# A change to a kernel

A Trainium2 kernel in Tile for eight cores. Each change is traced through the code before it is run; then its result is given, and at the end why.

## The inputs

From the reference program:

~~~python
D_MODEL = 1024
BATCH = 1
SEQ = 1024
DEPTH = 1
HEAD_DIM = 64
N_ATTN_HEADS = 8
N_DELTA_HEADS = 8
ATTN_WIDTH = N_ATTN_HEADS * HEAD_DIM
DELTA_WIDTH = N_DELTA_HEADS * HEAD_DIM
MIX_WIDTH = ATTN_WIDTH + DELTA_WIDTH
DILATED_BRANCHES = ((128, 1), (512, 4), (2048, 16))
PAD_UNIT = 2048
N_BUCKETS = 32
MAX_DISTANCE = 2048
CONV_WIDTH = 4
CHUNK = 64
D_FF = (8 * D_MODEL + 3 * 256 - 1) // (3 * 256) * 256
IN_WIDTH = 3 * ATTN_WIDTH + 4 * DELTA_WIDTH + 2 * N_DELTA_HEADS
EPS = 1e-6
NEG_INF = -1e30
kernel_name = 'hybrid_dilated_attn_gated_deltanet_block'
_drawn_inputs = setup_float32
def setup_float32(seed: int = 0) -> dict:
    key = jax.random.key(0)
    ks = jax.random.split(key, 20)
    f32 = jnp.float32
    def nrm(k, shape, scale):
        return jax.random.normal(k, shape, f32) * scale
    dt = jnp.exp(jax.random.uniform(ks[9], (DEPTH, N_DELTA_HEADS), f32,
                                    minval=math.log(1e-3), maxval=math.log(1e-1)))
    return {
        'x': nrm(ks[0], (BATCH, SEQ, D_MODEL), 1.0),
        'c': nrm(ks[1], (BATCH, D_MODEL), 1.0),
        'w_ada': nrm(ks[2], (DEPTH, D_MODEL, 6 * D_MODEL), 0.5 * D_MODEL ** -0.5),
        'b_ada': nrm(ks[3], (DEPTH, 6 * D_MODEL), 0.02),
        'norm_attn_g': 1.0 + nrm(ks[4], (DEPTH, D_MODEL), 0.05),
        'w_in': nrm(ks[5], (DEPTH, D_MODEL, IN_WIDTH), D_MODEL ** -0.5),
        'rel_bias': nrm(ks[6], (N_BUCKETS, N_ATTN_HEADS), 0.5),
        'conv_w': nrm(ks[7], (DEPTH, CONV_WIDTH, 3 * DELTA_WIDTH), CONV_WIDTH ** -0.5),
        'a_log': jnp.log(jax.random.uniform(ks[8], (DEPTH, N_DELTA_HEADS), f32, minval=1.0, maxval=16.0)),
        'dt_bias': dt + jnp.log(-jnp.expm1(-dt)),
        'delta_norm_g': 1.0 + nrm(ks[10], (DEPTH, HEAD_DIM), 0.05),
        'w_out': nrm(ks[11], (DEPTH, MIX_WIDTH, D_MODEL), MIX_WIDTH ** -0.5),
        'norm_ffn_g': 1.0 + nrm(ks[12], (DEPTH, D_MODEL), 0.05),
        'w_gate': nrm(ks[13], (DEPTH, D_MODEL, D_FF), D_MODEL ** -0.5),
        'w_up': nrm(ks[14], (DEPTH, D_MODEL, D_FF), D_MODEL ** -0.5),
        'w_down': nrm(ks[15], (DEPTH, D_FF, D_MODEL), D_FF ** -0.5),
        'final_norm_g': 1.0 + nrm(ks[16], (D_MODEL,), 0.05),
    }
def setup_float32(seed=0):
    import zlib
    import numpy as np
    out = dict(_drawn_inputs(seed))
    spreads = {}
    factors = {'b_ada': 2.762,
     'norm_attn_g': 4.117,
     'rel_bias': 3.551,
     'delta_norm_g': 7.742,
     'norm_ffn_g': 4.118}
    for name, (base, spread) in spreads.items():
        noise = np.random.default_rng([zlib.crc32(name.encode()), seed]).standard_normal(out[name].shape)
        drawn = base * np.exp(spread * noise) if base else spread * noise
        out[name] = __import__('jax').numpy.asarray(drawn.astype(out[name].dtype))
    for name, factor in factors.items():
        out[name] = (out[name] * factor).astype(out[name].dtype)
    return out
def setup_inputs():
    return {k: jnp.asarray(v).astype(jnp.bfloat16) for k, v in setup_float32(0).items()}
~~~

## The kernel

This version passes the check below.

~~~python
import math
import ml_dtypes
import numpy as np
import concourse.bass as bass
from concourse import mybir
from concourse.libnrt import PhysicalAddress, get_dma_mask_from_physical, logical_to_physical_core_id
BF = mybir.dt.bfloat16
F32 = mybir.dt.float32
ACT = mybir.ActivationFunctionType
OP = mybir.AluOpType
AX = mybir.AxisListType
RG = [list(range(8))]
EPS = 1e-6
LEVELS = (2, 4, 8, 16, 32)
def input_shard_spec():
    return {}
def _consts():
    bf = ml_dtypes.bfloat16
    i = np.arange(128)
    same = (i[:, None] // 64) == (i[None, :] // 64)
    ident = np.eye(128)
    e = (i % 64)[:, None]
    c = np.arange(64)[None, :]
    sgt = ((i[:, None] > i[None, :]) & same).astype(np.float32)
    cols = [ident, sgt, e == c, -1.0 * (e < c), e <= c]
    for b in (1,) + LEVELS:
        cols.append(((c // b) % 2 == 1) & (e // b == c // b - 1))
    cbf = np.concatenate([np.asarray(v, np.float32) for v in cols], axis=1).astype(bf)
    lmat = ((i[:, None] <= i[None, :]) & same).astype(np.float32)
    blk = same.astype(np.float32)
    qsc = np.ones((128, 1), np.float32)
    qsc[:64] = 0.125
    cf = np.concatenate([ident, lmat, sgt, blk, qsc], axis=1).astype(np.float32)
    m = np.arange(1152)
    d = 1023 - m
    dc = np.maximum(d, 0)
    df = np.maximum(dc, 1).astype(np.float32)
    large = 16 + (np.log(df / np.float32(16)) / np.float32(math.log(2048 / 16)) * np.float32(16)).astype(np.int32)
    bucket = np.where(dc < 16, dc, np.minimum(large, 31))
    cnt = ((d >= 0) & (d <= 128)).astype(np.int32)
    cnt = cnt + ((d >= 0) & (d <= 512) & (d % 4 == 0)) + ((d >= 0) & (d % 16 == 0))
    oh = np.zeros((35, 1152), np.float32)
    ok = cnt > 0
    oh[bucket[ok], m[ok]] = 1.0
    lc = np.log(np.maximum(cnt, 1)).astype(np.float32)
    hi = lc.astype(bf).astype(np.float32)
    oh[32] = hi
    oh[33] = lc - hi
    oh[34] = np.where(ok, 0.0, -1e30)
    return cbf, cf, oh.astype(bf)
def kernel(tc, ins, outs):
    nc = tc.nc
    V, S, G, T, SP = nc.vector, nc.scalar, nc.gpsimd, nc.tensor, nc.sync
    cbf_np, cf_np, oh_np = _consts()
    cbf_d = nc.inline_tensor(cbf_np, name="cbfc")
    cf_d = nc.inline_tensor(cf_np, name="cfc")
    oh_d = nc.inline_tensor(oh_np, name="ohc")
    scr = nc.dram_tensor("toep", [128 * 1152], F32)
    pid = SP.partition_id()
    x_d = ins["x"][0]
    wada = ins["w_ada"][0]
    win = ins["w_in"][0]
    def pb(ap, p=128):
        return ap.partition_broadcast(p)
    def dep(a, b):
        tc.add_manual_dep(a.ins, b.ins.name,
                          mybir.DependencyInfo(mybir.DependencyClass.Sync, mybir.DependencyReason.DATA), reason="order")
    def after(a, b):
        tc.add_manual_dep(a.ins, b.ins.name,
                          mybir.DependencyInfo(mybir.DependencyClass.NoSync, mybir.DependencyReason.SCHED_ONLY), reason="order")
    tab = {"pre": None, "ops": []}
    def table(setname):
        p = S.preload_act_table_set(setname) if setname else S.preload_act_table(ACT.Silu)
        for o in tab["ops"]:
            after(p, o)
        tab["pre"], tab["ops"] = p, []
    def act(out, in_, f, ph=None, **kw):
        i = S.activation(out, in_, f, **kw)
        t_ = ph or tab
        after(i, t_["pre"])
        t_["ops"].append(i)
        return i
    with (
        tc.sbuf_pool(name="wgt", bufs=1) as wp,
        tc.psum_pool(name="ps", bufs=1) as pp,
    ):
        def bank(dt=F32, nm="bk", tag="b"):
            return pp.tile([128, 512 if dt == F32 else 1024], dt, name=nm, tag=tag, bufs=3 if tag == "b" else 2)
        def abank(dt=F32, nm="ab", tag="s", bufs=2):
            return pp.tile([128, 512 if dt == F32 else 1024], dt, name=nm, tag=tag, bufs=bufs)
        table(None)
        cbf = wp.tile([128, cbf_np.shape[1]], BF, name="cbf")
        cf = wp.tile([128, cf_np.shape[1]], F32, name="cf")
        ba1 = wp.tile([1, 768], BF, name="ba1")
        hsc = wp.tile([128, 2], BF, name="hsc")
        ngb = wp.tile([128, 64], BF, name="ngb")
        modg = wp.tile([128, 8, 4], F32, name="modg")
        gcol = wp.tile([128, 24], F32, name="gcol")
        ysend = wp.tile([128, 1024], BF, name="ysend")
        xown = wp.tile([128, 1024], BF, name="xown")
        g2b = wp.tile([128, 1024], F32, name="g2b")
        wout = wp.tile([128, 8, 1024], BF, name="wout")
        wgt_gu = wp.tile([128, 2, 8, 1792], BF, name="wgt_gu")
        bb_cm = tc.sbuf_pool(name="bb", bufs=1)
        bp0 = bb_cm.__enter__()
        bq_cm = tc.sbuf_pool(name="bq", bufs=1)
        bp = bq = bq_cm.__enter__()
        ph_cm = tc.sbuf_pool(name="ph", bufs=1)
        ph = ph_cm.__enter__()
        hT = ph.tile([128, 8, 1024], BF, name="hT")
        wi = ph.tile([128, 8, 450], BF, name="wi")
        wa1 = ph.tile([128, 8, 512], BF, name="wa1", tag="wa", bufs=1)[:, :, 0:256]
        crow = ph.tile([24, 128], BF, name="crow")
        cw = ph.tile([12, 128], BF, name="cw")
        oh = ph.tile([35, 1152], BF, name="oh")
        rbc = ph.tile([35, 1], BF, name="rbc")
        V.memset(rbc[:], 1.0)
        S.dma_start(out=crow[0:8, :], in_=ins["c"][0].rearrange("(a b) -> a b", b=128))
        S.dma_start(out=cbf[:, 0:128], in_=cbf_d[:, 0:128])
        S.dma_start(out=crow[8:16, :], in_=ins["norm_attn_g"][0].rearrange("(a b) -> a b", b=128))
        S.dma_start(out=crow[16:24, :], in_=ins["norm_ffn_g"][0].rearrange("(a b) -> a b", b=128))
        SP.dma_start(out=wa1, in_=wada[:, bass.ds(pid * 256, 256)].rearrange("(t p) c -> p t c", p=128))
        SP.dma_start(out=ba1[:, 0:256], in_=ins["b_ada"][0:1, bass.ds(pid * 256, 256)])
        xr = []
        def load_x(t):
            xt = ph.tile([128, 1024], BF, name="xt", tag="xt", bufs=8)
            xr.append(xt)
            return SP.dma_start(out=xt[:], in_=x_d[128 * t:128 * t + 128, :])
        for t in range(4):
            load_x(t)
        late = []
        segs = [(0, 0), (64, 1536), (128, 512), (192, 2048), (256, 2560), (320, 1024), (384, 3072)]
        for dst, src in segs:
            late.append(SP.dma_start(out=wi[:, :, dst:dst + 64],
                                     in_=win[:, bass.ds(pid * 64 + src, 64)].rearrange("(t p) c -> p t c", p=128)))
        for dst, src in ((448, 3584), (449, 3592)):
            late.append(SP.dma_start(out=wi[:, :, dst:dst + 1],
                                     in_=win[:, bass.ds(pid + src, 1)].rearrange("(t p) c -> p t c", p=128)))
        for a in range(3):
            for hcol in (0, 64):
                SP.dma_start(out=cw[4 * a:4 * a + 4, hcol:hcol + 64],
                             in_=ins["conv_w"][0, :, bass.ds(pid * 64 + 512 * a, 64)])
        SP.dma_start(out=rbc[0:32, :], in_=ins["rel_bias"][:, bass.ds(pid, 1)])
        late.append(SP.dma_start(out=oh[:], in_=oh_d[:, :]))
        for t in range(4, 8):
            late.append(load_x(t))
        SP.dma_start(out=cbf[:, 128:], in_=cbf_d[:, 128:])
        SP.dma_start(out=cf[:], in_=cf_d[:, :])
        SP.dma_start(out=hsc[:, 0:1], in_=pb(ins["a_log"][0, bass.ds(pid, 1)]))
        SP.dma_start(out=hsc[:, 1:2], in_=pb(ins["dt_bias"][0, bass.ds(pid, 1)]))
        SP.dma_start(out=ngb[:], in_=pb(ins["delta_norm_g"][0]))
        SP.dma_start(out=ba1[:, 256:768], in_=ins["b_ada"][0:1, bass.ds(pid * 512 + 2048, 512)])
        ident = cbf[:, 0:128]
        sgtb = cbf[:, 128:256]
        i64 = cbf[:, 256:320]
        m_nsu = cbf[:, 320:384]
        m_iu = cbf[:, 384:448]
        def lvl(k):
            return cbf[:, 448 + 64 * k:512 + 64 * k].unsqueeze(1).to_broadcast([128, 8, 64])
        def b8(m):
            return m.unsqueeze(1).to_broadcast([128, 8, 64])
        identf = cf[:, 0:128]
        lmat = cf[:, 128:256]
        sgt = cf[:, 256:384]
        blk = cf[:, 384:512]
        qsc = cf[:, 512:513]
        epsc = wp.tile([128, 1], F32, name="epsc")
        mhalf = wp.tile([128, 1], F32, name="mhalf")
        V.memset(epsc[:], EPS)
        V.memset(mhalf[:], -0.5)
        ones_ms = wp.tile([128, 128], BF, name="ones_ms")
        V.memset(ones_ms[:], 1.0 / 1024)
        onesb = wp.tile([128, 128], BF, name="onesb")
        V.memset(onesb[:], 1.0)
        one1 = wp.tile([1, 1], BF, name="one1")
        V.memset(one1[:], 1.0)
        warm_in = bp0.tile([128, 1027], BF, name="kT")
        kT = warm_in
        V.memset(kT[:, 0:515], 0.0)
        wps = abank(F32, "wps", "t", 1)
        def warm(n, prev):
            for _ in range(n):
                w_ = T.matmul(wps[:], onesb[:], kT[:, 0:512], start=True, stop=True)
                if prev is not None:
                    after(w_, prev)
                prev = w_
            return prev
        wl = warm(4, None)
        pc = bank(BF, "pc", "p")
        pci = T.transpose(pc[:, 0:8], crow[0:8, :], ident[0:8, 0:8])
        after(pci, wl)
        wl = warm(4, pci)
        sc_c = wp.tile([128, 8], BF, name="sc_c")
        act(sc_c[:], pc[:, 0:8], ACT.Silu)
        pc2 = bank(BF, "pc2", "p")
        T.transpose(pc2[:, 0:24], crow[:], ident[0:24, 0:24])
        V.tensor_copy(gcol[:], pc2[:, 0:24])
        def ada(wt, nb, boff, nm):
            pm = bank(F32, "pm", "p")
            for f in range(nb):
                for kt in range(8):
                    mi = T.matmul(pm[:, f:f + 1], wt[:, kt, 128 * f:128 * f + 128], sc_c[:, kt:kt + 1],
                                  start=(kt == 0), stop=False)
                    after(mi, last["c"] if boff else wl)
                mi = T.matmul(pm[:, f:f + 1], ba1[:, boff + 128 * f:boff + 128 * f + 128], one1[:],
                         start=False, stop=True)
            if not boff:
                warm(18, mi)
            mine = wp.tile([128, nb], F32, name="mine_" + nm)
            return mine, (S.copy if boff else V.tensor_copy)(mine[:], pm[:, 0:nb])
        mod1 = wp.tile([128, 8, 2], F32, name="mod1")
        mine1, m1i = ada(wa1, 2, 0, "a")
        for l_ in late:
            dep(l_, m1i)
        with tc.collective(replica_groups=RG, shared_outs=[mod1[:]], sems=1) as cc:
            (r,) = cc.sems
            cc.remote_dma_broadcast_einops(mod1[:], mine1[:], remote_sem=r, repeat="R p f -> S p R f")
            cc.wait_inc(r, 16, acquire=[mod1[:]])
        mod1f = mod1[:].rearrange("p r f -> p (r f)")
        s1 = wp.tile([128, 8], F32, name="s1")
        s1i = V.scalar_tensor_tensor(s1[:], mod1f[:, 8:16], 1.0, gcol[:, 8:16], OP.add, OP.mult)
        sh1 = mod1f[:, 0:8]
        rb128 = ph.tile([35, 128], BF, name="rb128")
        rrow = ph.tile([128, 1152], F32, name="rrow")
        bias = bp0.tile([128, 1024], F32, name="bias")
        def toeplitz():
            after(V.tensor_copy(rb128[:], rbc[:].to_broadcast([35, 128])), last["V"])
            for q in range(3):
                pr = abank(F32, "pr")
                T.matmul(pr[:, 0:384], rb128[:], oh[:, 384 * q:384 * q + 384], start=True, stop=True)
                after(V.tensor_copy(rrow[:, 384 * q:384 * q + 384], pr[:, 0:384]), last["V"])
            SP.dma_start(out=scr[:].rearrange("(p c) -> p c", c=1152), in_=rrow[:])
            SP.dma_start(out=bias[:], in_=scr[127:127 + 128 * 1151].rearrange("(p c) -> p c", c=1151)[:, 0:1024])
        qT = bp0.tile([128, 1027], BF, name="qT")
        vT = bp0.tile([64, 1027], BF, name="vT")
        for t_ in (qT, vT):
            V.memset(t_[:, 0:3], 0.0)
        va = bp0.tile([128, 8, 64], BF, name="va")
        zba = bp0.tile([128, 8, 66], F32, name="zba")
        cwc = bp0.tile([128, 12], F32, name="cwc")
        dg = bp0.tile([128, 12, 64], BF, name="dg")
        xn = [None] * 8
        last = {}
        def x_stats(hh):
            for t in range(4 * hh, 4 * hh + 4):
                ss = ph.tile([128, 1], F32, name="ss", tag="ss", bufs=4)
                if t % 2:
                    junk = bp.tile([128, 1024], F32, name="sb", tag="sb", bufs=2)
                    i = V.tensor_tensor_reduce(junk[:], xr[t][:], xr[t][:], 1.0, 0.0, OP.mult, OP.add, ss[:])
                    e = "V"
                else:
                    junk = ph.tile([128, 1024], BF, name="junk", tag="junk", bufs=1)
                    i = S.activation(junk[:], xr[t][:], ACT.Square, accum_out=ss[:])
                    e = "S"
                if hh:
                    after(i, last[e])
                ms = ph.tile([128, 1], F32, name="ms", tag="ms", bufs=4)
                V.tensor_scalar(ms[:], ss[:], 1.0 / 1024, EPS, OP.mult, OP.add)
                rs = ph.tile([128, 1], F32, name="rs", tag="rs", bufs=4)
                G.tensor_tensor(rs[:], ms[:], mhalf[:], OP.pow)
                V.tensor_scalar(xr[t][:], xr[t][:], rs[:], None, OP.mult)
        def x_tr(hh):
            for dt in range(8):
                pt = abank(BF, "pt") if hh or dt % 3 == 2 else bank(BF, "pt", "bp"[dt % 3])
                for q in range(4):
                    T.transpose(pt[:, 128 * q:128 * q + 128], xr[4 * hh + q][:, 128 * dt:128 * dt + 128], ident)
                dst = hT[:, dt, 512 * hh:512 * hh + 512]
                if dt not in (2, 5, 7):
                    last["V"] = V.tensor_scalar(dst, pt[:, 0:512], s1[:, dt:dt + 1], sh1[:, dt:dt + 1], OP.mult, OP.add)
                else:
                    last["S"] = S.activation(dst, pt[:, 0:512], ACT.Identity, bias=sh1[:, dt:dt + 1], scale=s1[:, dt:dt + 1])
        def proj_z(hh):
            for t in range(4 * hh, 4 * hh + 4, 2):
                pz = bank(F32, "pz", "p")
                for q in range(2):
                    for kt in range(8):
                        T.matmul(pz[:, 130 * q:130 * q + 130], hT[:, kt, 128 * (t + q):128 * (t + q) + 128], wi[:, kt, 320:450],
                                 start=(kt == 0), stop=(kt == 7))
                pzv = pz[:, 0:260].rearrange("p (t c) -> p t c", c=130)
                V.tensor_copy(zba[:, t:t + 2, :], pzv[:, :, 64:130])
                V.tensor_copy(va[:, t:t + 2, :], pzv[:, :, 0:64])
        def proj_t(hh, which):
            cs = slice(512 * hh, 512 * hh + 512)
            ds_ = slice(3 + 512 * hh, 3 + 512 * hh + 512)
            for ti, (dst, off, m) in enumerate(((qT, 0, 128), (kT, 128, 128), (vT, 256, 64))):
                if ti not in which:
                    continue
                pj = bank(F32, "pj", "p")
                for kt in range(8):
                    T.matmul(pj[0:m, :], wi[:, kt, off:off + m], hT[:, kt, cs], start=(kt == 0), stop=(kt == 7))
                if ti == 0:
                    S.activation(dst[:, ds_], pj[:], ACT.Identity, scale=qsc)
                else:
                    V.tensor_copy(dst[0:m, ds_], pj[0:m, :])
        def z_silu(hh):
            act(zba[:, 4 * hh:4 * hh + 4, 0:64], zba[:, 4 * hh:4 * hh + 4, 0:64], ACT.Silu)
        x_stats(0)
        x_tr(0)
        toeplitz()
        proj_t(0, (0, 1))
        x_stats(1)
        x_tr(1)
        pcw = bank(BF, "pcw", "p")
        T.transpose(pcw[:, 0:12], cw[:], ident[0:12, 0:12])
        V.tensor_copy(cwc[:], pcw[:, 0:12])
        for a in range(3):
            lo = 64 if a < 2 else 0
            for tap in range(4):
                j = 4 * a + tap
                V.tensor_scalar(dg[lo:lo + 64, j, :], ident[lo:lo + 64, lo:lo + 64], cwc[lo:lo + 64, j:j + 1], None, OP.mult)
        wa2 = ph.tile([128, 8, 512], BF, name="wa2", tag="wa", bufs=1)
        SP.dma_start(out=wa2[:], in_=wada[:, bass.ds(pid * 512 + 2048, 512)].rearrange("(t p) c -> p t c", p=128))
        SP.dma_start(out=xown[:], in_=x_d[bass.ds(pid * 128, 128), :])
        SP.dma_start(out=wout[0:64], in_=ins["w_out"][0, 0:512, :].rearrange("(r p) c -> p r c", p=64))
        SP.dma_start(out=wout[64:128], in_=ins["w_out"][0, 512:1024, :].rearrange("(r p) c -> p r c", p=64))
        for g in range(7):
            for a, nm in enumerate(("w_gate", "w_up")):
                SP.dma_start(out=wgt_gu[:, a, :, 256 * g:256 * g + 256],
                             in_=ins[nm][0, :, 256 * g:256 * g + 256].rearrange("(t p) c -> p t c", p=128))
        i64b = i64.unsqueeze(1).to_broadcast([128, 4, 64])
        St = bp0.tile([128, 8, 64], BF, name="St")
        Yseq = bp0.tile([128, 8, 2, 64], BF, name="Yseq")
        hscf = bp0.tile([128, 2], F32, name="hscf")
        nea = bp0.tile([128, 1], F32, name="nea")
        def f2(ap):
            return ap.rearrange("p a b -> p (a b)")
        def v3(ap):
            return ap.rearrange("p (a b) -> p a b", b=64)
        def bc(col):
            return col.unsqueeze(2).to_broadcast([128, 4, 64])
        def b4(m):
            return m.unsqueeze(1).to_broadcast([128, 4, 64])
        CH = [(p, h_, slice(64 * h_, 64 * h_ + 64)) for p in range(4) for h_ in range(2)]
        class Half:
            pass
        H = [Half(), Half()]
        gp = []
        def gate_tiles(hh):
            h = H[hh]
            h.dt = lambda nm, n, dt=F32: bp0.tile([128, n], dt, name=f"{nm}{hh}")
            h.beta, h.eg = h.dt("beta", 4), h.dt("eg", 12)
            h.DTs = bp0.tile([128, 4, 64], BF, name=f"DTs{hh}")
            h.DTi = bp0.tile([128, 4, 64], BF, name=f"DTi{hh}")
        def gates(hh):
            h = H[hh]
            gate_tiles(hh)
            ts = slice(4 * hh, 4 * hh + 4)
            if hh == 0:
                V.tensor_copy(hscf[:], hsc[:])
                act(nea[:], hscf[:, 0:1], ACT.Exp)
                V.tensor_scalar(nea[:], nea[:], -1.0, None, OP.mult)
            ua, ex, l1, gg = h.dt("ua", 4), h.dt("ex", 8), h.dt("l1", 4), h.dt("gg", 4)
            V.tensor_scalar(ua[:], zba[:, ts, 65], hscf[:, 1:2], None, OP.add)
            V.tensor_scalar(ex[:, 0:4], zba[:, ts, 64], -1.0, None, OP.mult)
            V.scalar_tensor_tensor(ex[:, 4:8], ua[:], -1.0, ua[:], OP.mult, OP.min)
            act(ex[:], ex[:], ACT.Exp)
            act(l1[:], ex[:, 4:8], ACT.Ln, bias=1.0)
            V.tensor_scalar(h.beta[:], ex[:, 0:4], 1.0, None, OP.add)
            V.reciprocal(h.beta[:], h.beta[:])
            V.scalar_tensor_tensor(l1[:], ua[:], 0.0, l1[:], OP.max, OP.add)
            V.tensor_scalar(gg[:], l1[:], nea[:], None, OP.mult)
            rg = ph.tile([128, 4, 64], F32, name="rg", tag="rg", bufs=1)
            V.tensor_tensor(rg[:], b4(m_iu), bc(gg[:]), OP.mult)
            pg = abank(F32, "pg")
            T.matmul(pg[:, 0:4], lmat, gg[:], start=True, stop=True)
            T.matmul(pg[:, 4:8], sgt, gg[:], start=True, stop=True)
            T.matmul(pg[:, 8:12], blk, gg[:], start=True, stop=True)
            T.matmul(pg[:, 256:512], sgt, f2(rg[:]), start=True, stop=True)
            act(h.eg[:], pg[:, 0:12], ACT.Exp)
            DTb = ph.tile([128, 4, 64], BF, name="DTb", tag="DTb", bufs=1)
            act(f2(DTb[:]), pg[:, 256:512], ACT.Exp)
            G.tensor_tensor(h.DTs[:], DTb[:], b4(m_nsu), OP.mult)
            G.tensor_tensor(h.DTi[:], DTb[:], b4(m_iu), OP.mult)
        def conv(hh, bp, part=""):
            h = H[hh]
            if part != "v":
                h.qkv = bp.tile([128, 3, 4, 64], BF, name=f"qkv{hh}")
            tg = "p" if hh else "b"
            def mm(ps, a, src, off):
                lo = 64 if a < 2 else 0
                for t in range(4):
                    for tap in range(4):
                        c = 512 * hh + 128 * t + tap
                        i = T.matmul(ps[:, off + 64 * t:off + 64 * t + 64], src[lo:lo + 64, c:c + 128],
                                     dg[lo:lo + 64, 4 * a + tap, :], start=(tap == 0), stop=(tap == 3))
                return i
            if part != "v":
                pqk = bank(F32, "pqk", tg)
                mm(pqk, 0, qT, 0)
                last["c"] = mm(pqk, 1, kT, 256)
                act(h.qkv[:, 0:2].rearrange("p a t c -> p (a t c)"), pqk[:], ACT.Silu)
            if part != "qk":
                pv = bank(F32, "pv", tg)
                mm(pv, 2, vT, 0)
                vo = h.qkv[:, 2].rearrange("p t c -> p (t c)")
                if part == "v":
                    ev = bp.tile([128, 256], F32, name="ev")
                    V.tensor_scalar(ev[:], pv[:, 0:256], -40.0, None, OP.max)
                    act(ev[:], ev[:], ACT.Exp, scale=-1.0)
                    act(ev[:], ev[:], ACT.Ln, bias=1.0)
                    act(ev[:], ev[:], ACT.Exp, scale=-1.0)
                    V.tensor_tensor(vo, pv[:, 0:256], ev[:], OP.mult)
                else:
                    act(vo, pv[:, 0:256], ACT.Silu)
        def delta(hh, bp):
            h = H[hh]
            alt = "p" if hh else "b"
            def sm(nm, n=4, dt=F32):
                return bp.tile([128, n], dt, name=f"{nm}_{hh}")
            def t3(nm, w=64, dt=BF, **kw):
                return bp.tile([128, 4, w], dt, name=f"{nm}_{hh}", **kw)
            sq = bq.tile([128, 8, 64], BF, name=f"sq{hh}", tag="sq", bufs=1)
            qk2 = h.qkv[:, 0:2].rearrange("p a t c -> p (a t) c")
            V.tensor_tensor(sq[:], qk2, qk2, OP.mult)
            s2 = bq.tile([128, 8], F32, name=f"s2{hh}")
            V.tensor_reduce(s2[:], sq[:], AX.X, OP.add)
            act(s2[:], s2[:], ACT.Ln, bias=epsc[:])
            rn = bq.tile([128, 8], F32, name=f"rn{hh}")
            act(rn[:], s2[:], ACT.Exp, scale=-0.5)
            qs, ks, vs = h.qkv[:, 0], h.qkv[:, 1], h.qkv[:, 2]
            ck = rn[:, 4:8]
            kk = bp.tile([128, 4, 2, 64], BF, name=f"kk{hh}")
            kbq = bp.tile([128, 4, 2, 64], BF, name=f"kbq{hh}")
            qg, kd, R = t3("qg"), t3("kd"), t3("R", 128)
            ckb, cq, cqg, ckbg, ckd = sm("ckb"), sm("cq"), sm("cqg"), sm("ckbg"), sm("ckd")
            V.tensor_tensor(ckb[:], ck, h.beta[:], OP.mult)
            V.tensor_tensor(kbq[:, :, 0, :], ks, bc(ckb[:]), OP.mult)
            V.tensor_tensor(kk[:, :, 0, :], ks, bc(ck), OP.mult)
            V.tensor_scalar(cq[:], rn[:, 0:4], 0.125, None, OP.mult)
            V.tensor_tensor(kbq[:, :, 1, :], qs, bc(cq[:]), OP.mult)
            S.copy(kk[:, :, 1, :], kk[:, :, 0, :])
            V.tensor_tensor(ckbg[:], ckb[:], h.eg[:, 0:4], OP.mult)
            V.tensor_tensor(ckd[:], ck, h.eg[:, 4:8], OP.mult)
            V.tensor_tensor(cqg[:], cq[:], h.eg[:, 0:4], OP.mult)
            G.tensor_tensor(R[:, :, 64:128], ks, bc(ckbg[:]), OP.mult)
            G.tensor_tensor(R[:, :, 0:64], vs, bc(h.beta[:]), OP.mult)
            kkT = bp.tile([128, 512], BF, name=f"kkT{hh}")
            kbqT = bp.tile([128, 512], BF, name=f"kbqT{hh}")
            for src, dst, eng in ((kbq, kbqT, V), (kk, kkT, S)):
                pt = bank(BF, "ptk", alt if eng is V else "b")
                for t in range(4):
                    T.transpose(pt[:, 128 * t:128 * t + 128], src[:, t].rearrange("p a c -> p (a c)"), ident)
                if eng is V:
                    V.tensor_copy(dst[:], pt[:, 0:512])
                else:
                    S.copy(dst[:], pt[:, 0:512])
            NAT, h.QKT = t3("NAT"), t3("QKT")
            pa, pa2 = bank(F32, "pa"), bank(F32, "pa2", alt)
            for lo, dst in ((0, pa), (64, pa2)):
                for p, h_, rw in CH:
                    c = 128 * p + 64 * h_
                    T.matmul(dst[rw, 64 * p:64 * p + 64], kkT[lo:lo + 64, c:c + 64], kbqT[lo:lo + 64, c:c + 64], start=True, stop=True)
            V.tensor_tensor(NAT[:], v3(pa[:, 0:256]), h.DTs[:], OP.mult)
            NATb = []
            for k in range(6):
                nb = t3(f"nat{k}")
                (V if k < 2 else G).tensor_tensor(nb[:], NAT[:], cbf[:, 448 + 64 * k:512 + 64 * k].unsqueeze(1).to_broadcast([128, 4, 64]), OP.mult)
                NATb.append(nb)
            Y = t3("Y", tag=f"Y{hh}", bufs=2)
            V.tensor_tensor(Y[:], NATb[0][:], i64b, OP.add)
            X = t3("X", tag=f"X{hh}", bufs=2)
            p1 = bank(F32, "p1")
            for p, h_, rw in CH:
                T.matmul(p1[rw, 64 * p:64 * p + 64], NATb[0][rw, p, :], i64[rw, :], start=True, stop=True)
            V.tensor_tensor(X[:], v3(p1[:, 0:256]), i64b, OP.add)
            V.tensor_tensor(h.QKT[:], v3(pa2[:, 0:256]), h.DTi[:], OP.mult)
            G.tensor_tensor(kd[:], ks, bc(ckd[:]), OP.mult)
            G.tensor_tensor(qg[:], qs, bc(cqg[:]), OP.mult)
            for k in range(1, 6):
                if hh and k == 4:
                    dout(0, bq)
                T1 = t3("T1", tag=f"T1{hh}", bufs=2)
                Yn = t3("Y", tag=f"Y{hh}", bufs=2)
                Xn = t3("X", tag=f"X{hh}", bufs=2) if k < 5 else None
                p1 = bank(F32, "p1", alt)
                for p, h_, rw in CH:
                    T.matmul(p1[rw, 64 * p:64 * p + 64], NATb[k][rw, p, :], X[rw, p, :], start=True, stop=True)
                V.tensor_tensor(T1[:], v3(p1[:, 0:256]), i64b, OP.add)
                if Xn is not None:
                    p3 = bank(F32, "p3")
                    for p, h_, rw in CH:
                        T.matmul(p3[rw, 64 * p:64 * p + 64], Y[rw, p, :], T1[rw, p, :], start=True, stop=True)
                    V.tensor_copy(f2(Xn[:]), p3[:, 0:256])
                p2 = bank(F32, "p2", alt)
                for p, h_, rw in CH:
                    T.matmul(p2[rw, 64 * p:64 * p + 64], T1[rw, p, :], Y[rw, p, :], start=True, stop=True)
                S.copy(f2(Yn[:]), p2[:, 0:256])
                X, Y = Xn, Yn
            qgT = t3("qgT")
            pq = bank(BF, "pq", alt)
            for p, h_, rw in CH:
                T.transpose(pq[rw, 64 * p:64 * p + 64], qg[rw, p, :], ident[rw, rw])
            S.copy(f2(qgT[:]), pq[:, 0:256])
            eglI = t3("eglI", dt=F32)
            G.tensor_tensor(eglI[:], i64b, bc(h.eg[:, 8:12]), OP.mult)
            h.UW = t3("UW", 128)
            pu = bank(F32, "pu")
            for p, h_, rw in CH:
                T.matmul(pu[rw, 128 * p:128 * p + 128], Y[rw, p, :], R[rw, p, :], start=True, stop=True)
            V.tensor_copy(f2(h.UW[:, 0:2, :]), pu[:, 0:256])
            S.copy(f2(h.UW[:, 2:4, :]), pu[:, 256:512])
            h.GT, h.PT, h.Bm = t3("GT"), t3("PT"), t3("Bm", dt=F32)
            pgt, pbm = bank(F32, "pgt", alt), bank(F32, "pbm")
            for p, h_, rw in CH:
                T.matmul(pgt[rw, 64 * p:64 * p + 64], h.UW[rw, p, 64:128], kd[rw, p, :], start=True, stop=True)
            for p, h_, rw in CH:
                T.matmul(pbm[64 - 64 * h_:128 - 64 * h_, 64 * p:64 * p + 64], kd[rw, p, :], h.UW[rw, p, 0:64], start=True, stop=True)
            V.tensor_tensor(h.GT[:], eglI[:], v3(pgt[:, 0:256]), OP.subtract)
            S.copy(f2(h.Bm[:]), pbm[:, 0:256])
            ppt = bank(F32, "ppt", alt)
            for p, h_, rw in CH:
                T.matmul(ppt[rw, 64 * p:64 * p + 64], h.UW[rw, p, 64:128], h.QKT[rw, p, :], start=True, stop=True)
            V.tensor_tensor(h.PT[:], qgT[:], v3(ppt[:, 0:256]), OP.subtract)
        def scan(hh):
            h = H[hh]
            pst = bank(F32, "pst")
            for n in range(8 * hh, min(8 * hh + 8, 15)):
                p, h_ = n // 2, n % 2
                rw = slice(64 * h_, 64 * h_ + 64)
                rn_ = slice(64 - 64 * h_, 128 - 64 * h_)
                pn = (n + 1) // 2
                if n == 0:
                    V.tensor_copy(St[rn_, 0, :], h.Bm[rn_, 0, :])
                    continue
                pc_ = slice(64 * (n % 8), 64 * (n % 8) + 64)
                T.matmul(pst[rn_, pc_], h.GT[rw, p - 4 * hh, :], St[rw, p, :], start=True, stop=True)
                V.tensor_tensor(St[rn_, pn, :], pst[rn_, pc_], h.Bm[rn_, p - 4 * hh, :], OP.add)
        def dout(hh, bp):
            h = H[hh]
            po = bank(F32, "po", "p" if hh else "b")
            for p, h_, rw in CH:
                n = 8 * hh + 2 * p + h_
                T.matmul(po[rw, 64 * p:64 * p + 64], h.QKT[rw, p, :], h.UW[rw, p, 0:64], start=True, stop=(n == 0))
                if n > 0:
                    T.matmul(po[rw, 64 * p:64 * p + 64], h.PT[rw, p, :], St[rw, 4 * hh + p, :], start=False, stop=True)
            zh = zba[:, 4 * hh:4 * hh + 4, 0:64]
            G.tensor_tensor(zh, zh, b4(ngb[:]), OP.mult)
            sqo = bp.tile([128, 4, 64], BF, name=f"sqo{hh}")
            S.activation(f2(sqo[:]), po[:, 0:256], ACT.Square)
            y1 = bp.tile([128, 4, 64], F32, name=f"y1{hh}")
            V.tensor_tensor(y1[:], v3(po[:, 0:256]), zh, OP.mult)
            so = bp.tile([128, 4], F32, name=f"so{hh}")
            V.tensor_reduce(so[:], sqo[:], AX.X, OP.add)
            act(so[:], so[:], ACT.Ln, bias=epsc[:], scale=1.0 / 64)
            ro = bp.tile([128, 4], F32, name=f"ro{hh}")
            act(ro[:], so[:], ACT.Exp, scale=-0.5)
            V.tensor_tensor(Yseq[:, 4 * hh:4 * hh + 4, 1, :], y1[:], bc(ro[:]), OP.mult)
        def attn(i):
            n = 128 * (i + 1)
            sb = bp.tile([128, 1024], F32, name="sb", tag="sb", bufs=2)
            mx = bp.tile([128, 2], F32, name="mx", tag="mx", bufs=3)
            nchunk = (n + 511) // 512
            for q in range(nchunk):
                w = min(512, n - 512 * q)
                psx = abank(F32, "psx")
                T.matmul(psx[:, 0:w], qT[0:64, 3 + 128 * i:131 + 128 * i], kT[0:64, 3 + 512 * q:3 + 512 * q + w],
                         start=True, stop=True)
                off = 896 - 128 * i + 512 * q
                V.tensor_tensor_reduce(sb[:, 512 * q:512 * q + w], psx[:, 0:w], bias[:, off:off + w],
                                       1.0, -3.0e38, OP.add, OP.max, mx[:, q:q + 1])
            nm = bp.tile([128, 1], F32, name="nm", tag="nm", bufs=3)
            if nchunk == 2:
                V.tensor_scalar(nm[:], mx[:, 0:1], mx[:, 1:2], -1.0, OP.max, OP.mult)
            else:
                V.tensor_scalar(nm[:], mx[:, 0:1], -1.0, None, OP.mult)
            P = bp.tile([128, 1024], BF, name="P", tag="P", bufs=2)
            den = bp.tile([128, 1], F32, name="den", tag="den", bufs=3)
            act(P[:, 0:n], sb[:, 0:n], ACT.Exp, bias=nm[:], accum_out=den[:])
            ptp = abank(BF, "ptp", "t", 1)
            for j in range(i + 1):
                T.transpose(ptp[:, 128 * j:128 * j + 128], P[:, 128 * j:128 * j + 128], ident)
            PTs = bp.tile([128, 1024], BF, name="PTs", tag="PTs", bufs=2)
            (S.copy if i % 2 and i > 1 else V.tensor_copy)(PTs[:, 0:n], ptp[:, 0:n])
            pov = abank(F32, "pov", "t", 1)
            for j in range(i + 1):
                T.matmul(pov[:, 0:64], PTs[:, 128 * j:128 * j + 128], va[:, j, :], start=(j == 0), stop=(j == i))
            rd = bp.tile([128, 1], F32, name="rd", tag="rd", bufs=3)
            V.reciprocal(rd[:], den[:])
            V.tensor_scalar(Yseq[:, i, 0, :], pov[:, 0:64], rd[:], None, OP.mult)
        LE = "natural_log_exp_and_others"
        proj_t(0, (2,))
        proj_z(0)
        conv(0, bp)
        z_silu(0)
        table(LE)
        gates(0)
        proj_z(1)
        proj_t(1, (0, 1))
        delta(0, bp)
        gates(1)
        xoT = wp.tile([128, 8, 128], BF, name="xoT")
        pxo = abank(BF, "pxo", "t", 1)
        for dt in range(8):
            T.transpose(pxo[:, 128 * dt:128 * dt + 128], xown[:, 128 * dt:128 * dt + 128], ident)
        S.copy(xoT[:].rearrange("p a b -> p (a b)"), pxo[:])
        scan(0)
        attn(0)
        table(None)
        z_silu(1)
        conv(1, bp, "qk")
        table(LE)
        attn(1)
        mine2, _ = ada(wa2, 4, 256, "b")
        with tc.collective(replica_groups=RG, shared_outs=[modg[:]], sems=1) as cc:
            (r,) = cc.sems
            cc.remote_dma_broadcast_einops(modg[:], mine2[:], remote_sem=r, repeat="R p f -> S p R f")
            cc.wait_inc(r, 16, acquire=[modg[:]])
        modf = modg[:].rearrange("p r f -> p (r f)")
        g1, sh2, sc2, g2 = modf[:, 0:8], modf[:, 8:16], modf[:, 16:24], modf[:, 24:32]
        proj_t(1, (2,))
        conv(1, bp, "v")
        ph_cm.__exit__(None, None, None)
        bq1_cm = tc.sbuf_pool(name="bq1", bufs=1, reuse_waits="tile")
        bp1 = bq1_cm.__enter__()
        def sm(nm, n=8, dt=F32):
            return bp1.tile([128, n], dt, name=nm)
        delta(1, bp1)
        scan(1)
        dout(1, bp1)
        g2h = bp1.tile([128, 8, 128], BF, name="g2h")
        g2l = bp1.tile([128, 8, 128], BF, name="g2l")
        g2hc = sm("g2hc", 8, BF)
        G.tensor_copy(g2hc[:], g2)
        g2lc = sm("g2lc")
        G.tensor_tensor(g2lc[:], g2, g2hc[:], OP.subtract)
        idb = ident.unsqueeze(1).to_broadcast([128, 8, 128])
        G.tensor_tensor(g2h[:], idb, g2hc[:].unsqueeze(2).to_broadcast([128, 8, 128]), OP.mult)
        G.tensor_tensor(g2l[:], idb, g2lc[:].unsqueeze(2).to_broadcast([128, 8, 128]), OP.mult)
        for i in range(2, 6):
            attn(i)
        for i in range(6, 8):
            attn(i)
        for hh in range(2):
            pyt = bank(BF, "pyt", "p")
            for t in range(4):
                lastt = T.transpose(pyt[:, 128 * t:128 * t + 128], Yseq[:, 4 * hh + t].rearrange("p a c -> p (a c)"), ident)
            V.tensor_copy(ysend[:, 512 * hh:512 * hh + 512], pyt[:, 0:512])
        for q in range(2):
            pgb = abank(F32, "pgb")
            for g_, st_ in ((g2h, True), (g2l, False)):
                gm = T.matmul(pgb[:], onesb[:], g_[:, 4 * q:4 * q + 4, :].rearrange("p a b -> p (a b)"), start=st_, stop=not st_)
                after(gm, lastt)
            V.tensor_copy(g2b[:, 512 * q:512 * q + 512], pgb[:])
        bq1_cm.__exit__(None, None, None)
        bq_cm.__exit__(None, None, None)
        bb_cm.__exit__(None, None, None)
        with tc.sbuf_pool(name="tail", bufs=1, reuse_waits="tile") as tp:
            yall = tp.tile([128, 8, 128], BF, name="yall")
            with tc.collective(replica_groups=RG, shared_outs=[yall[:]], sems=1) as cc:
                (r,) = cc.sems
                cc.remote_dma_broadcast_einops(yall[:], ysend[:], remote_sem=r, rearrange="R p (S f) -> S p R f")
                ytrig = cc.last_trigger
                cc.wait_inc(r, 16, acquire=[yall[:]])
            s2c = tp.tile([128, 8], F32, name="s2c")
            V.scalar_tensor_tensor(s2c[:], sc2, 1.0, gcol[:, 16:24], OP.add, OP.mult)
            x1T = tp.tile([128, 8, 128], F32, name="x1T")
            sqx = tp.tile([128, 8, 128], BF, name="sqx")
            pss = bank(F32, "pss", "p")
            for q in range(4):
                pw = bank(F32, "pw")
                for j in range(2):
                    dt = 2 * q + j
                    for rk in range(8):
                        T.matmul(pw[:, 128 * j:128 * j + 128], wout[:, rk, 128 * dt:128 * dt + 128], yall[:, rk, :],
                                      start=(rk == 0), stop=(rk == 7))
                for j in range(2):
                    dt = 2 * q + j
                    V.scalar_tensor_tensor(x1T[:, dt, :], pw[:, 128 * j:128 * j + 128], g1[:, dt:dt + 1], xoT[:, dt, :], OP.mult, OP.add)
                S.activation(sqx[:, 2 * q:2 * q + 2, :], x1T[:, 2 * q:2 * q + 2, :], ACT.Square)
            for dt in range(8):
                T.matmul(pss[:, 0:128], ones_ms[:], sqx[:, dt, :], start=(dt == 0), stop=(dt == 7))
            lsx = tp.tile([128, 128], F32, name="lsx")
            act(lsx[:], pss[:, 0:128], ACT.Ln, bias=epsc[:])
            rsx = tp.tile([128, 128], F32, name="rsx")
            act(rsx[:], lsx[:], ACT.Exp, scale=-0.5)
            wgu2 = tp.tile([128, 2, 8, 1024], BF, name="wgu2")
            for g in range(7, 11):
                for a, nm in enumerate(("w_gate", "w_up")):
                    dep(SP.dma_start(out=wgu2[:, a, :, 256 * (g - 7):256 * (g - 7) + 256],
                                     in_=ins[nm][0, :, 256 * g:256 * g + 256].rearrange("(t p) c -> p t c", p=128)), ytrig)
            wdn = tp.tile([128, 22, 1024], BF, name="wdn")
            for g in range(11):
                d_ = SP.dma_start(out=wdn[:, 2 * g:2 * g + 2, :],
                                  in_=ins["w_down"][0, 256 * g:256 * g + 256, :].rearrange("(t p) c -> p t c", p=128))
                dep(d_, ytrig)
            fgb = tp.tile([128, 1024], BF, name="fgb")
            SP.dma_start(out=fgb[:], in_=pb(ins["final_norm_g"][:]))
            h2 = tp.tile([128, 8, 128], BF, name="h2")
            hh_ = tp.tile([128, 8, 128], F32, name="hh_", tag="ta", bufs=1)
            for dt in range(8):
                if dt % 2 == 0:
                    hlast = V.tensor_tensor(hh_[:, dt:dt + 2, :], x1T[:, dt:dt + 2, :],
                                            rsx[:].unsqueeze(1).to_broadcast([128, 2, 128]), OP.mult)
                if dt % 3 != 2:
                    tab["ops"].append(S.activation(h2[:, dt, :], hh_[:, dt, :], ACT.Identity, bias=sh2[:, dt:dt + 1],
                                                   scale=s2c[:, dt:dt + 1]))
                else:
                    G.tensor_scalar(h2[:, dt, :], hh_[:, dt, :], s2c[:, dt:dt + 1], sh2[:, dt:dt + 1], OP.mult, OP.add)
            table(None)
            gact = tp.tile([128, 22, 128], BF, name="gact")
            x1r = tp.tile([128, 1024], F32, name="x1r")
            for g in range(6):
                nt = min(4, 22 - 4 * g)
                pgu = [bank(F32, "pga"), bank(F32, "pup", "p")]
                for a in range(2):
                    for j in range(nt):
                        f = 4 * g + j
                        for kt in range(8):
                            T.matmul(pgu[a][:, 128 * j:128 * j + 128], (wgt_gu[:, a, kt, 128 * f:128 * f + 128] if f < 14 else wgu2[:, a, kt, 128 * (f - 14):128 * (f - 14) + 128]), h2[:, kt, :],
                                     start=(kt == 0), stop=(kt == 7))
                w = 128 * nt
                sg = tp.tile([128, 512], F32, name="sg", tag="sg", bufs=2)
                act(sg[:, 0:w], pgu[0][:, 0:w], ACT.Silu)
                V.tensor_tensor(gact[:, 4 * g:4 * g + nt, :].rearrange("p a b -> p (a b)"), pgu[1][:, 0:w], sg[:, 0:w], OP.mult)
                if g == 1:
                    for q in range(2):
                        pxr = abank(F32, "pxr")
                        for j in range(4):
                            T.transpose(pxr[:, 128 * j:128 * j + 128], x1T[:, 4 * q + j, :], identf)
                        after(V.tensor_copy(x1r[:, 512 * q:512 * q + 512], pxr[:]), hlast)
            x2 = tp.tile([128, 1024], F32, name="x2", tag="ta", bufs=1)
            x2g = tp.tile([128, 1024], F32, name="x2g", tag="tb", bufs=1)
            ssf = tp.tile([128, 3], F32, name="ssf")
            table(LE)
            for q, (c0, c1) in enumerate(((0, 512), (512, 896), (896, 1024))):
                cs, w = slice(c0, c1), c1 - c0
                jk2 = tp.tile([128, 512], BF, name="jk2", tag="jk2", bufs=2)
                py = abank(F32, "py")
                for f in range(22):
                    T.matmul(py[:, 0:w], gact[:, f, :], wdn[:, f, cs], start=(f == 0), stop=(f == 21))
                V.tensor_tensor(x2[:, cs], py[:, 0:w], g2b[:, cs], OP.mult)
                V.tensor_tensor(x2[:, cs], x2[:, cs], x1r[:, cs], OP.add)
                S.activation(jk2[:, 0:w], x2[:, cs], ACT.Square, accum_out=ssf[:, q:q + 1])
                G.tensor_tensor(x2g[:, cs], x2[:, cs], fgb[:, cs], OP.mult)
            mf = tp.tile([128, 1], F32, name="mf")
            V.tensor_reduce(mf[:], ssf[:], AX.X, OP.add)
            act(mf[:], mf[:], ACT.Ln, bias=epsc[:], scale=1.0 / 1024)
            rf = tp.tile([128, 1], F32, name="rf")
            act(rf[:], mf[:], ACT.Exp, scale=-0.5)
            of = tp.tile([128, 1024], BF, name="of")
            S.activation(of[:, 0:384], x2g[:, 0:384], ACT.Copy, scale=rf[:])
            V.tensor_scalar(of[:, 384:1024], x2g[:, 384:1024], rf[:], None, OP.mult)
            oall = wout
            with tc.collective(replica_groups=RG, shared_outs=[oall[:]], sems=7) as cc:
                rs_ = cc.sems
                for arm in tc.SwitchCoreId([mybir.EngineType.Pool]):
                    lg, nd = arm.logical, arm.node_id_4
                    rank = lg % 8
                    root = lg - rank
                    here = [logical_to_physical_core_id(root + k, nd) for k in range(8)]
                    assert here[rank] == arm.pa.phys
                    dst = PhysicalAddress.from_phys(here[0], node_id=nd)
                    masks = [get_dma_mask_from_physical(h_, here[0]) for h_ in here]
                    if rank:
                        cc.remote_dma(oall[:, rank, :], of[:], remote_sem=rs_[rank - 1], pid=dst.pnc, routing_id=dst.rid,
                                      dma_engine_mask=masks[rank])
                    else:
                        cc.wait_entry_barrier(synchronizes=[oall[:]])
                        for k in range(1, 8):
                            cc.wait_inc(rs_[k - 1], masks[k].bit_count(), acquire=[oall[:, k, :]])
            SP.dma_start(out=outs[0][0][0:128, :], in_=of[:])
            for rk in range(1, 8):
                SP.dma_start(out=outs[0][0][128 * rk:128 * rk + 128, :], in_=oall[:, rk, :])
~~~

## The check

Each version is built for the chip and then run in the instruction-level simulator with its race detector on. The run must end, and the outputs must be finite and agree with the reference within bounds. A version can fail by a data race, a semaphore race, a deadlock, NaN or inf, wrong values, a read of memory that it has not written, or a refusal by the build. The simulator fills memory that was never written with NaN and refuses most reads of bytes that still belong to an earlier tile. Tile gives a tile its slot at its first write; tiles of one tag take their slots in the order in which the code first writes them, while other ready work may be reordered; a deadlock over slots is found when the kernel is built. The race detector takes semaphore waits and drains, with what follows from them, as order. Queue order serves between TensorE's matmuls and transposes, except in the row-tile case below; on another engine it does not order a compute instruction's write after an earlier compute instruction's read, whatever the distance. It also counts as data races, when nothing orders them, two engines on one PSUM bank and 32-partition quadrant, reads included; two matmuls from different row tiles of one tiling mode into one bank and quadrant; and two Pool instructions in which different Q7 cores both read or both write the same 16 partitions, the cores being counted from each operand's start partition. A wait on an engine's compute instruction covers its earlier compute instructions. Most reads of SBUF or PSUM bytes last written under another tensor's name are refused, padding included.

## Change 1, to the kernel above

~~~diff
--- before.py
+++ after.py
@@ -68,6 +68,13 @@
     def after(a, b):
         tc.add_manual_dep(a.ins, b.ins.name,
                           mybir.DependencyInfo(mybir.DependencyClass.NoSync, mybir.DependencyReason.SCHED_ONLY), reason="order")
+    chain = {"T": None, "on": False}
+    def to(i):
+        if chain["on"]:
+            if chain["T"] is not None:
+                after(i, chain["T"])
+            chain["T"] = i
+        return i
     tab = {"pre": None, "ops": []}
     def table(setname):
         p = S.preload_act_table_set(setname) if setname else S.preload_act_table(ACT.Silu)
@@ -136,14 +143,14 @@
         for dst, src in ((448, 3584), (449, 3592)):
             late.append(SP.dma_start(out=wi[:, :, dst:dst + 1],
                                      in_=win[:, bass.ds(pid + src, 1)].rearrange("(t p) c -> p t c", p=128)))
+        for t in range(4, 8):
+            late.append(load_x(t))
         for a in range(3):
             for hcol in (0, 64):
                 SP.dma_start(out=cw[4 * a:4 * a + 4, hcol:hcol + 64],
                              in_=ins["conv_w"][0, :, bass.ds(pid * 64 + 512 * a, 64)])
         SP.dma_start(out=rbc[0:32, :], in_=ins["rel_bias"][:, bass.ds(pid, 1)])
         late.append(SP.dma_start(out=oh[:], in_=oh_d[:, :]))
-        for t in range(4, 8):
-            late.append(load_x(t))
         SP.dma_start(out=cbf[:, 128:], in_=cbf_d[:, 128:])
         SP.dma_start(out=cf[:], in_=cf_d[:, :])
         SP.dma_start(out=hsc[:, 0:1], in_=pb(ins["a_log"][0, bass.ds(pid, 1)]))
@@ -227,8 +234,8 @@
             after(V.tensor_copy(rb128[:], rbc[:].to_broadcast([35, 128])), last["V"])
             for q in range(3):
                 pr = abank(F32, "pr")
-                T.matmul(pr[:, 0:384], rb128[:], oh[:, 384 * q:384 * q + 384], start=True, stop=True)
-                after(V.tensor_copy(rrow[:, 384 * q:384 * q + 384], pr[:, 0:384]), last["V"])
+                to(T.matmul(pr[:, 0:384], rb128[:], oh[:, 384 * q:384 * q + 384], start=True, stop=True))
+                S.copy(rrow[:, 384 * q:384 * q + 384], pr[:, 0:384])
             SP.dma_start(out=scr[:].rearrange("(p c) -> p c", c=1152), in_=rrow[:])
             SP.dma_start(out=bias[:], in_=scr[127:127 + 128 * 1151].rearrange("(p c) -> p c", c=1151)[:, 0:1024])
         qT = bp0.tile([128, 1027], BF, name="qT")
@@ -254,16 +261,14 @@
                     e = "S"
                 if hh:
                     after(i, last[e])
-                ms = ph.tile([128, 1], F32, name="ms", tag="ms", bufs=4)
-                V.tensor_scalar(ms[:], ss[:], 1.0 / 1024, EPS, OP.mult, OP.add)
                 rs = ph.tile([128, 1], F32, name="rs", tag="rs", bufs=4)
-                G.tensor_tensor(rs[:], ms[:], mhalf[:], OP.pow)
-                V.tensor_scalar(xr[t][:], xr[t][:], rs[:], None, OP.mult)
+                G.tensor_scalar(rs[:], ss[:], 1024 * EPS, -0.5, OP.add, OP.pow)
+                V.tensor_scalar(xr[t][:], xr[t][:], rs[:], 32.0, OP.mult, OP.mult)
         def x_tr(hh):
             for dt in range(8):
                 pt = abank(BF, "pt") if hh or dt % 3 == 2 else bank(BF, "pt", "bp"[dt % 3])
                 for q in range(4):
-                    T.transpose(pt[:, 128 * q:128 * q + 128], xr[4 * hh + q][:, 128 * dt:128 * dt + 128], ident)
+                    to(T.transpose(pt[:, 128 * q:128 * q + 128], xr[4 * hh + q][:, 128 * dt:128 * dt + 128], ident))
                 dst = hT[:, dt, 512 * hh:512 * hh + 512]
                 if dt not in (2, 5, 7):
                     last["V"] = V.tensor_scalar(dst, pt[:, 0:512], s1[:, dt:dt + 1], sh1[:, dt:dt + 1], OP.mult, OP.add)
@@ -274,8 +279,8 @@
                 pz = bank(F32, "pz", "p")
                 for q in range(2):
                     for kt in range(8):
-                        T.matmul(pz[:, 130 * q:130 * q + 130], hT[:, kt, 128 * (t + q):128 * (t + q) + 128], wi[:, kt, 320:450],
-                                 start=(kt == 0), stop=(kt == 7))
+                        to(T.matmul(pz[:, 130 * q:130 * q + 130], hT[:, kt, 128 * (t + q):128 * (t + q) + 128], wi[:, kt, 320:450],
+                                    start=(kt == 0), stop=(kt == 7)))
                 pzv = pz[:, 0:260].rearrange("p (t c) -> p t c", c=130)
                 V.tensor_copy(zba[:, t:t + 2, :], pzv[:, :, 64:130])
                 V.tensor_copy(va[:, t:t + 2, :], pzv[:, :, 0:64])
@@ -287,7 +292,7 @@
                     continue
                 pj = bank(F32, "pj", "p")
                 for kt in range(8):
-                    T.matmul(pj[0:m, :], wi[:, kt, off:off + m], hT[:, kt, cs], start=(kt == 0), stop=(kt == 7))
+                    to(T.matmul(pj[0:m, :], wi[:, kt, off:off + m], hT[:, kt, cs], start=(kt == 0), stop=(kt == 7)))
                 if ti == 0:
                     S.activation(dst[:, ds_], pj[:], ACT.Identity, scale=qsc)
                 else:
@@ -295,19 +300,21 @@
         def z_silu(hh):
             act(zba[:, 4 * hh:4 * hh + 4, 0:64], zba[:, 4 * hh:4 * hh + 4, 0:64], ACT.Silu)
         x_stats(0)
+        chain["on"] = True
         x_tr(0)
-        toeplitz()
         proj_t(0, (0, 1))
         x_stats(1)
-        x_tr(1)
+        proj_t(0, (2,))
         pcw = bank(BF, "pcw", "p")
-        T.transpose(pcw[:, 0:12], cw[:], ident[0:12, 0:12])
+        to(T.transpose(pcw[:, 0:12], cw[:], ident[0:12, 0:12]))
         V.tensor_copy(cwc[:], pcw[:, 0:12])
         for a in range(3):
             lo = 64 if a < 2 else 0
             for tap in range(4):
                 j = 4 * a + tap
-                V.tensor_scalar(dg[lo:lo + 64, j, :], ident[lo:lo + 64, lo:lo + 64], cwc[lo:lo + 64, j:j + 1], None, OP.mult)
+                (V if a < 2 else G).tensor_scalar(dg[lo:lo + 64, j, :], ident[lo:lo + 64, lo:lo + 64], cwc[lo:lo + 64, j:j + 1], None, OP.mult)
+        x_tr(1)
+        toeplitz()
         wa2 = ph.tile([128, 8, 512], BF, name="wa2", tag="wa", bufs=1)
         SP.dma_start(out=wa2[:], in_=wada[:, bass.ds(pid * 512 + 2048, 512)].rearrange("(t p) c -> p t c", p=128))
         SP.dma_start(out=xown[:], in_=x_d[bass.ds(pid * 128, 128), :])
@@ -381,8 +388,8 @@
                 for t in range(4):
                     for tap in range(4):
                         c = 512 * hh + 128 * t + tap
-                        i = T.matmul(ps[:, off + 64 * t:off + 64 * t + 64], src[lo:lo + 64, c:c + 128],
-                                     dg[lo:lo + 64, 4 * a + tap, :], start=(tap == 0), stop=(tap == 3))
+                        i = to(T.matmul(ps[:, off + 64 * t:off + 64 * t + 64], src[lo:lo + 64, c:c + 128],
+                                        dg[lo:lo + 64, 4 * a + tap, :], start=(tap == 0), stop=(tap == 3)))
                 return i
             if part != "v":
                 pqk = bank(F32, "pqk", tg)
@@ -578,7 +585,6 @@
             V.reciprocal(rd[:], den[:])
             V.tensor_scalar(Yseq[:, i, 0, :], pov[:, 0:64], rd[:], None, OP.mult)
         LE = "natural_log_exp_and_others"
-        proj_t(0, (2,))
         proj_z(0)
         conv(0, bp)
         z_silu(0)
@@ -586,6 +592,7 @@
         gates(0)
         proj_z(1)
         proj_t(1, (0, 1))
+        chain["on"] = False
         delta(0, bp)
         gates(1)
         xoT = wp.tile([128, 8, 128], BF, name="xoT")
~~~

### Trace

1. Hunks in order.
 - New `chain` and `to`: while on, each wrapped TensorE instruction gets a NoSync edge to the previous wrapped one.
 - The loads of x tiles 4..7 move ahead of the `cw`, `rbc` and `oh` DMAs on SP.
 - `toeplitz`: matmuls are wrapped, and `rrow` is now copied from PSUM by ScalarE without an edge.
 - `x_stats`: `ms` is gone, one Pool `tensor_scalar` makes `rs`, and `xr` is scaled by `rs` and 32.
 - `x_tr`, `proj_z`, `proj_t` and `conv` are wrapped.
 - Order: `chain["on"]` precedes `x_tr(0)`; `proj_t(0, (2,))`, `pcw` and `dg` come before `x_tr(1)`; `toeplitz` comes after it; `dg` for a = 2 goes to Pool; the chain goes off before `delta(0, bp)`.

2. Is `to` sound as Python? It returns `i` in every case, so `last["c"] = mm(pqk, 1, kT, 256)` still receives the last matmul. In `conv(1, ...)` the chain is off and nothing is added. `after` uses `a.ins` and `b.ins`; `after(pci, wl)` already does so with a transpose and a matmul. The first wrapped instruction, the dt = 0 transpose of `x_tr(0)`, finds None and gets no edge.

3. Do the edges contradict data or slot order? The chain in code order is `x_tr(0)`, pj for q, k, v, `pcw`, `x_tr(1)`, three `pr`, `proj_z(0)`, `conv(0)`, `proj_z(1)`, `proj_t(1, (0, 1))`. A cycle needs an earlier link that waits on a later one.
 Tag "p" (2 slots): `pc, pc2, pm`, pt of dt 1, 4, 7, three pj, `pcw`, pz twice, pz twice, pj twice. That is also chain order.
 Tag "b" (3 slots): pt of dt 0, 3, 6, then `pqk`, `pv`, then delta's tiles.
 Tag "s" (2 slots): pt of dt 2, 5, eight pt of `x_tr(1)`, three `pr`, then `pg`.
 No tag asks for first writes in an order opposite to the chain.

4. First trips: with `pm` in a "p" slot, does `x_tr(0)` block the collective it needs? The evacuation of `pt` needs `s1`, hence `mod1`, hence `mine1` from `ada(wa1, ...)`. The ada matmuls and the warm matmuls are unwrapped and depend on no chained instruction (`after(mi, last["c"] if boff else wl)` gives `wl` for boff = 0). The dt = 4 tile takes the slot `pm` leaves once `V.tensor_copy(mine[:], ...)` has run; dt = 7 waits for dt = 1's evacuation after the collective. Nothing returns to the chain.

5. Middle trips: `x_stats(1)` waits on `last["V"]` (dt 6) and `last["S"]` (dt 7) of `x_tr(0)`. The chained `proj_t(0, ...)` and `pcw` need `hT` columns 0..511, `wi`, `cw` and `ident`, none from `x_stats(1)`. `x_tr(1)` then needs `xr[4..7]`, whose DMAs depend on `m1i` only. For `toeplitz`, `last["V"]` is now dt 6 of `x_tr(1)`, earlier in the chain, so the `rb128` edge points backward. `oh` and `rbc` come from SP DMAs and, for `rbc`, also from the early memset; none of these waits on the chain. No cycle.

6. Last trips: `gates(0)` lies inside the chained stretch but its matmuls are unwrapped. Does a chained item need it? `proj_z(1)` and `proj_t(1, (0, 1))` need hT columns 512..1023, `wi` and "p" slots; `zba`, `va`, qT and kT copies free those. `table(LE)` must follow `z_silu(0)` and the conv silus, which need `proj_z(0)` and `conv(0)`, and no chained instruction needs LE. The unwrapped `pg` waits for `pr` slots, freed by `S.copy`.

7. Is the ScalarE copy legal and safe? It reads fp32 PSUM and writes fp32 SBUF. It is outside `tab`; the Trainium skill's ScalarE page says copy is filler in every table set, so either active set gives the right result. `rrow` is written whole, 3 × 384 = 1152 columns, before the SP store, which depends on all three through the tile. The bias load follows through `scr` as before; its readers are in `attn`, all written after.

8. Arithmetic of `rs`: before, (ss/1024 + EPS)^-0.5. Now (ss + 1024·EPS)^-0.5 × 32, and 32 = 1024^0.5, so the two are equal. The product in `V.tensor_scalar(xr[t][:], xr[t][:], rs[:], 32.0, OP.mult, OP.mult)` rounds to bf16 only at the write, and no value overflows: ss near 1024 gives rs near 0.031.

9. Are the operands legal? The Pool instruction reads fp32 `ss` in SBUF with two immediates; pow already ran on Pool in `tensor_tensor`, and a Pool `tensor_scalar` already appears in the `h2` lines. Whether Pool takes pow as the second op of `tensor_scalar` is not stated by the Trainium skill; this stays a small risk. The VectorE form mixes a [P, 1] fp32 pointer with an fp32 immediate, which the `nm` line also does. `mhalf` is now written and unread, which harms nothing.

10. Tags `ss` and `rs`, 4 slots each: t = 4 takes a slot of one of t = 0..3, released by the Pool read of `ss` and the VectorE read of `rs`. Those are ahead of `x_tr(0)`, which `x_stats(1)` follows. The reads are tracked tile accesses, so the cross-engine waits come from Tile.

11. `dg` on Pool: for a = 2, lo = 0, the output is `dg[0:64, 8..11, :]`, with inputs `ident[0:64, 0:64]` and `cwc[0:64, j:j+1]`. All start at partition 0, so cores 0..3 touch their own 64 partitions; other Pool operands start at 0 too, so no two cores share 16 partitions. VectorE writes `dg[64:128, 0..7, :]`, disjoint. `conv` reads `dg[0:64, 8..11]` for vT only: written by Pool, waited on by TensorE. Nothing touches PSUM from Pool, since `cwc` is the SBUF copy.

12. Could Pool's order trap `x_tr(1)`? If a `dg` instruction stands ahead of an `rs`, it waits for `cwc`, then `pcw`, which is ahead of `x_tr(1)` in the chain and needs no `rs` of t ≥ 4. It drains.

13. Moved `proj_t(0, (2,))`: it writes vT[:, 3:515] after the memset of columns 0..2, and `conv(0)` reads up to 384 + 3 + 128 = 515. `proj_t(1, (0, 1))` writes q and k from 515, so the overlap with `conv(0)` is empty. The warm matmuls read kT[:, 0:512] before the k copy; Tile tracks that write after read.

14. PSUM rows: does a NoSync edge replace a needed wait between row tiles? `conv` runs q and k from partitions 64..127 into `pqk`, and v from 0..63 into `pv`, separate banks. Bank reuse passes through an evacuation that is waited on. The K = 35 `pr` and K = 12 `pcw` matmuls start at row 0, and each has its own bank.

15. The DMA reorder on SP moves independent loads; each reader waits on its own tile. SBUF use shrinks by `ms`.

16. Weighing: no fault was found. The riskiest new thing is the TensorE chain against PSUM slots, closed because each tag's first-write order agrees with the chain and no chained link needs `gates(0)` or `delta`. What remains is the builder's acceptance of Pool add-then-pow. The forecast is a pass.

Verdict before the run: it passes the check (chance of passing: 87 in 100).

### Result

The version was refused by the build.

~~~text
AssertionError: tensor_scalar on nc.gpsimd: op0=add and op1=pow must each be one of bypass, add, subtract, mult, max, min, is_equal, is_gt, is_ge, is_le, is_lt, the Pool engine's TENSOR_SCALAR op set (neuron-cc: NCC_IXCG966 "Instruction engine check failed (Pool)"; a bit-vector op pair is a Vector-engine-only form there, NCC_IBIR766). not_equal and the bit-vector ops run on nc.vector.tensor_scalar; divide, pow, mod and abs_max on neither engine's tensor_scalar
~~~

## Trying a fix

Step 9 only left this open as a risk. The build refuses `G.tensor_scalar(rs[:], ss[:], 1024 * EPS, -0.5, OP.add, OP.pow)` in `x_stats`: op0=add is in Pool's TENSOR_SCALAR set, op1=pow is not. The change fused the old VectorE `ms` instruction and the Pool `tensor_tensor` power into that line. The message also denies pow to VectorE's `tensor_scalar`, so moving the line there cures nothing. A repair can add 1024 * EPS with an allowed op and take the power through `tensor_tensor`, with `mhalf` as the exponent, the form that the passing kernel built. Both can stay on Pool, which keeps VectorE free of the `ms` instruction and leaves the scaling by 32.0 valid. The other Pool `tensor_scalar` lines, `dg` for a = 2 and `h2`, use mult or mult with add, so they need no edit.

~~~diff
--- before.py
+++ after.py
@@ -263,5 +263,7 @@
                     after(i, last[e])
                 rs = ph.tile([128, 1], F32, name="rs", tag="rs", bufs=4)
-                G.tensor_scalar(rs[:], ss[:], 1024 * EPS, -0.5, OP.add, OP.pow)
+                ms = ph.tile([128, 1], F32, name="ms", tag="ms", bufs=4)
+                G.tensor_scalar(ms[:], ss[:], 1024 * EPS, None, OP.add)
+                G.tensor_tensor(rs[:], ms[:], mhalf[:], OP.pow)
                 V.tensor_scalar(xr[t][:], xr[t][:], rs[:], 32.0, OP.mult, OP.mult)
         def x_tr(hh):
~~~

Add alone is in Pool's set, and the power returns to its proven form, so the refusal goes. The value stays (ss + 1024 * EPS)^-0.5, times 32.0 later. `ms` restores the four small slots of the passing kernel; both Pool instructions start at partition 0, so each Q7 core keeps its own partitions, and Tile tracks the read of `ms`. The remaining risk is a fault hidden behind the refusal: the matmul chain over PSUM slots or the Pool `dg` lines. Chance of passing: 87 in 100.

The patched version passed the check.

The run confirms that the split form builds and that the whole changed kernel passes, the chain and the Pool `dg` lines included; it was not run on a chip. The patch cures the fault for the check. It gives up two small parts of the change: the single Pool instruction for `rs`, now two, and the removal of the `ms` tile. No other printed line needs mending.

## Why change 1 failed

The rule is the build's own message: each op of a Pool `tensor_scalar` is checked against the op set of that instruction, whatever the engine takes in another instruction form. Before the change, Pool took the power through `tensor_tensor`, whose exponent is the [128, 1] tile `mhalf`, and VectorE's `ms` line used only mult and add.

On a chip. The build refuses this version, so no program exists and nothing reaches a chip.

The trace in hindsight. Step 9 went wrong. It singled out the right line and even the right question, whether Pool takes pow as second op of `tensor_scalar`, then left it as "a small risk", and step 16 forecast a pass. It leaned on "pow already ran on Pool in `tensor_tensor`" and on the `h2` lines, but those use `OP.mult, OP.add`. Acceptance in one instruction form was carried over to another.

The printed code hinted otherwise: the earlier kernel kept a constant tile, `mhalf`, whose only reader was the pow `tensor_tensor`, and no `tensor_scalar` in it uses pow. Step 9 noted `mhalf` unread and called it harmless instead of asking why it existed. The op list itself comes from the message.

Step 8's arithmetic holds, and the patched version still rests on it. Steps 3 to 6, on the chain and the slots, agree with the pass of the patched version.

To carry over. When a change moves an op into a Pool `tensor_scalar`, for instance by folding a `tensor_tensor` with a constant tile into an immediate, check each op against that instruction's own op set: by the message, pow is accepted in neither engine's `tensor_scalar`. A constant tile that the edit leaves unread is a cue to ask why the immediate was not used before.
